# A change to a kernel

A Trainium2 kernel in raw Bass. Each change is traced through the code before it is run; then its result is given, and at the end why.

## The inputs

From the reference program:

~~~python
D_MODEL = 1024
BATCH = 1
SEQ = 256
DEPTH = 2
HEAD_DIM = 64
BLOCK = 128
EPS = 1e-6
DIL_PAIRS = ((128, 1), (512, 4), (2048, 16))
DIL_SLOTS = 6
A_HEADS = 18
A_WIDTH = A_HEADS * HEAD_DIM
A_OUT = DIL_SLOTS * HEAD_DIM
SSD_INNER = 2 * D_MODEL
SSD_HEADDIM = 64
SSD_HEADS = SSD_INNER // SSD_HEADDIM
SSD_GROUPS = 8
SSD_HPG = SSD_HEADS // SSD_GROUPS
SSD_STATE = 128
SSD_CONV = 4
SSD_CHUNK = 128
SSD_CONV_DIM = SSD_INNER + 2 * SSD_GROUPS * SSD_STATE
SB_HEADS = 18
SB_WIDTH = SB_HEADS * HEAD_DIM
N_BRANCHES = 3
IN_SPLITS = (A_WIDTH, A_WIDTH, A_WIDTH, SB_WIDTH, SB_WIDTH, SB_WIDTH,
             SSD_INNER, SSD_CONV_DIM, SSD_HEADS, N_BRANCHES * D_MODEL)
IN_WIDTH = 3 * A_WIDTH + 3 * SB_WIDTH + SSD_INNER + SSD_CONV_DIM + SSD_HEADS + N_BRANCHES * D_MODEL
PEER_HEADS = 8
PEER_NKEYS = 128
PEER_EXPERTS = PEER_NKEYS * PEER_NKEYS
PEER_DKEY = 128
PEER_TOPK = 16
PEER_TOKEN_BLOCK = 128
kernel_name = 'hybrid_dilated_ssd_stickbreak_peer'
def setup_inputs(seed: int = 0) -> dict:
    key = jax.random.key(seed)
    ks = jax.random.split(key, 20)
    def nrm(k, shape, scale):
        return jax.random.normal(k, shape, jnp.float32) * scale
    dt0 = jnp.exp(jax.random.uniform(ks[5], (DEPTH, SSD_HEADS), jnp.float32)
                  * (math.log(0.1) - math.log(0.001)) + math.log(0.001))
    return {
        'x': nrm(ks[0], (BATCH, SEQ, D_MODEL), 1.0),
        'norm_mix_g': 1.0 + nrm(ks[1], (DEPTH, D_MODEL), 0.02),
        'w_in': nrm(ks[2], (DEPTH, D_MODEL, IN_WIDTH), D_MODEL ** -0.5),
        'conv_w': nrm(ks[3], (DEPTH, SSD_CONV, SSD_CONV_DIM), SSD_CONV ** -0.5),
        'conv_b': nrm(ks[4], (DEPTH, SSD_CONV_DIM), 0.02),
        'dt_bias': dt0 + jnp.log(-jnp.expm1(-dt0)),
        'a_log': jnp.log(jax.random.uniform(ks[6], (DEPTH, SSD_HEADS), jnp.float32, 1.0, 16.0)),
        'd_skip': 1.0 + nrm(ks[7], (DEPTH, SSD_HEADS), 0.02),
        'ssd_norm_g': 1.0 + nrm(ks[8], (DEPTH, SSD_INNER), 0.02),
        'w_branch_a': nrm(ks[9], (DEPTH, A_OUT, D_MODEL), A_OUT ** -0.5),
        'w_branch_b': nrm(ks[10], (DEPTH, SSD_INNER, D_MODEL), SSD_INNER ** -0.5),
        'w_branch_c': nrm(ks[11], (DEPTH, SB_WIDTH, D_MODEL), SB_WIDTH ** -0.5),
        'w_out': nrm(ks[12], (DEPTH, D_MODEL, D_MODEL), D_MODEL ** -0.5),
        'norm_ffn_g': 1.0 + nrm(ks[13], (DEPTH, D_MODEL), 0.02),
        'peer_w_query': nrm(ks[14], (DEPTH, D_MODEL, PEER_HEADS * 2 * PEER_DKEY), D_MODEL ** -0.5),
        'peer_sub_keys': nrm(ks[15], (DEPTH, PEER_HEADS, 2, PEER_NKEYS, PEER_DKEY), PEER_DKEY ** -0.5),
        'peer_down': nrm(ks[16], (DEPTH, PEER_EXPERTS, D_MODEL), D_MODEL ** -0.5),
        'peer_up': nrm(ks[17], (DEPTH, PEER_EXPERTS, D_MODEL), PEER_HEADS ** -0.5),
        'final_norm_g': 1.0 + nrm(ks[18], (D_MODEL,), 0.02),
    }
def setup_inputs(seed=0):
    import zlib
    import numpy as np
    out = dict(_drawn_inputs(seed))
    spreads = {}
    factors = {}
    for name, (base, spread) in spreads.items():
        noise = np.random.default_rng([zlib.crc32(name.encode()), seed]).standard_normal(out[name].shape)
        drawn = base * np.exp(spread * noise) if base else spread * noise
        out[name] = jnp.asarray(drawn.astype(out[name].dtype))
    for name, factor in factors.items():
        out[name] = (out[name] * factor).astype(out[name].dtype)
    return out
~~~

## The kernel

This version passes the check below. Parts that the changes do not touch are left out, as marked.

~~~python
from contextlib import ExitStack
import numpy as np
import concourse.bass as bass
from concourse import mybir
F32 = mybir.dt.float32
F32R = mybir.dt.float32r
BF16 = mybir.dt.bfloat16
U32 = mybir.dt.uint32
ALU = mybir.AluOpType
ACT = mybir.ActivationFunctionType
AX = mybir.AxisListType
P = 128
LAYERS, SEQ, D = 2, 256, 1024
TT = SEQ // P
KD = D // P
HD = 64
A_HEADS, A_SLOTS, A_GROUPS = 18, 6, 3
DILATION = (1, 4, 16)
A_W, C_W, A_OUT = A_HEADS * HD, 18 * HD, A_SLOTS * HD
C_HEADS = 18
SSD_IN, GROUPS, HPG, NSTATE = 2048, 8, 4, 128
SSD_H = GROUPS * HPG
CONV = SSD_IN + 2 * GROUPS * NSTATE
KEYS, TOPK, RH = 128, 16, 8
EPS = 1e-6
NEG = -3.0e38
RING = 4
CW = 512
V_CH, QK_CH, X_CH, Z_CH, G_CH = 5, 9, 8, 4, 6
C_V, C_QK = 0, V_CH
C_X = C_QK + QK_CH
C_Z = C_X + X_CH
C_G = C_Z + Z_CH
CHUNKS = C_G + G_CH
U_C = 4 * CHUNKS
U_B = U_C + 2 * (C_W + A_OUT) // (2 * P)
U_O = U_B + 2 * SSD_IN // (2 * P)
U_Q = U_O + KD
U_K = (U_Q + 8, U_Q + 17)
FIRST = KEYS // 2
U_E = U_K[1] + 1
U_U = U_E + FIRST
U_S = U_U + FIRST
UNITS = U_E + 2 * KEYS
LOW_POOL = U_K[0]
LOW_MIXED = (U_U + FIRST // 2 + RING) // RING * RING
AHEAD, GATE_EXP = 32, 28
HOT = 4
BANK_TOKENS = CW // FIRST
BATCHES, GROUPS_OF_ROUTES = SEQ // HOT, SEQ // BANK_TOKENS
assert GROUPS_OF_ROUTES == FIRST - AHEAD == FIRST // 2 and BANK_TOKENS == 2 * HOT
V_COLS = 2 * A_W + SSD_H
def chunk_of_stream(c):
    return 4 * c if c < CHUNKS else U_Q + 4 * (c - CHUNKS) + (c >= CHUNKS + 2)
def slot_units(slot):
    return len(range(slot, UNITS, RING))
# ... lines 57 to 64 stand in the diff
        order[a0 + 4 + 4 * j].append(("a_mix", j))
    for j in range(A_SLOTS):
        order[a0 + 4 * j].append(("a_score", j))
    c0 = a0 + 4 * A_SLOTS + 1
    for p in range(C_HEADS // 2):
        order[c0 + 2 + 4 * p].append(("c_sum", p))
        order[c0 + 4 + 4 * p].append(("c_mix", p))
    for p in range(C_HEADS // 2):
        order[c0 + 4 * p].append(("c_score", p))
# ... lines 74 to 90 stand in the diff
    order[U_O + 1].append(("turn_merged", 1))
    order[U_K[0]].append(("key_scores", 0))
    for i in range(4):
        order[U_K[0] + 2 + 2 * i].append(("top_keys", i))
# ... lines 95 to 100 stand in the diff
        def at(name, shape, offset, dtype=F32):
            return nc.alloc_sbuf_tensor_at(name, [P, *shape], dtype, offset=base + 4 * offset)
        fence = ctx.enter_context(nc.sbuf_tensor("fence", [P, 53200], F32))
# ... lines 104 to 107 left out
        w_hi = at("w_hi", [RING, 1024], 10240, F32R)
        w_lo = at("w_lo", [RING, 1024], 14336, F32R)
# ... lines 110 to 118 left out
        xt = at("xt", [32, SEQ], ar + 13888)
# ... lines 120 to 161 left out
        q_hi = at("q_hi", [16, SEQ], ar + 16384, F32R)
        q_lo = at("q_lo", [16, SEQ], ar + 16384 + 4096, F32R)
        sc = at("sc", [TT, 16, KEYS], ar)
# ... lines 165 to 172 left out
        pick = at("pick", [3, TT, RH, TOPK], tk + 3072)
# ... lines 174 to 189 left out
        pp = ctx.enter_context(nc.psum_tensor("pp", [P, 4, 512], F32))
        pm = ctx.enter_context(nc.psum_tensor("pm", [P, 4, 512], F32))
        class Signal:
            def __init__(self, name, per_layer, start=0):
                self.sem = ctx.enter_context(nc.semaphore(name))
                self.per, self.start = per_layer, start
            def at(self, l, n):
                return l * self.per + (n + self.start)
        sg_raw = [Signal(f"raw_landed{s}", 16 * slot_units(s)) for s in range(RING)]
        sg_hi = Signal("high_ready", UNITS, 1)
        sg_lo = [Signal(f"low_ready{s}", slot_units(s), 1) for s in range(RING)]
        sg_used = Signal("unit_used", UNITS, 1)
        sg_sq, sg_root, sg_rstd, sg_xn = (Signal(n, 4) for n in ("squares", "roots", "rstd_ready", "xn_ready"))
        sg_turn, sg_hh, sg_hl = Signal("xn_turned", 16), Signal("h_high", 32), Signal("h_low", 32)
        sg_ev, sg_cv, sg_xs, sg_ql = Signal("chunk_out", 28), Signal("conv_step", 128), Signal("conv_silu", 4), Signal("query_low", 4)
        sg_dt, sg_dta, sg_dtp = Signal("dt_vector", 4), Signal("dt_scalar", 5), Signal("dt_sums", 1)
        sg_as, sg_ab, sg_am, sg_ae, sg_ar = Signal("a_scores", 18), Signal("a_biased", 18), Signal("a_max", 6), Signal("a_exp", 6), Signal("a_scaled", 12)
        sg_at, sg_ap, sg_apv, sg_ay = Signal("a_turned", 18), Signal("a_turned_out", 18), Signal("a_mixed", 6), Signal("a_out", 6)
        sg_cz, sg_cl, sg_csp, sg_cc = Signal("c_scores", 18), Signal("c_log", 54), Signal("c_softplus", 18), Signal("c_summed", 18)
        sg_cw, sg_cpv, sg_cy = Signal("c_weights", 18), Signal("c_mixed", 9), Signal("c_out", 9)
        sg_sr, sg_s1, sg_sgm, sg_se, sg_sb = Signal("s_steps", 16), Signal("s_turned", 16), Signal("s_segments", 16), Signal("s_decay", 16), Signal("s_bt_out", 8)
        sg_sc, sg_sx, sg_sm, sg_s2, sg_st, sg_sd = Signal("s_cb_out", 16), Signal("s_inputs", 16), Signal("s_masked", 16), Signal("s_products", 16), Signal("s_state_out", 8), Signal("s_sum", 48)
        sg_yh, sg_yl = Signal("y_high", 3), Signal("y_low", 3)
        sg_bq, sg_br, sg_bt, sg_bh, sg_bl = Signal("b_squares", 3), Signal("b_rstd", 1), Signal("b_turned", 16), Signal("b_high", 16), Signal("b_low", 16)
# ... lines 214 to 220 stand in the diff
        sg_hot, sg_rt, sg_free = Signal("one_hots", 2 * BATCHES), Signal("routes", 2 * BATCHES, 2), Signal("route_banks_free", 2 * GROUPS_OF_ROUTES, 2)
        sg_ge, sg_gl = Signal("gelu", KEYS), Signal("weighted", 3 * FIRST)
        sg_wm, sg_gh, sg_gw = Signal("hidden_weighted", FIRST // 4), Signal("hidden_high", FIRST), Signal("hidden_low", FIRST)
# ... lines 224 to 227 left out
        sg_mix = Signal("mix_constants", 48)
        s_fin = ctx.enter_context(nc.semaphore("final_step"))
        s_fina = ctx.enter_context(nc.semaphore("final_scalar"))
        s_out = ctx.enter_context(nc.semaphore("out_stored"))
        s_fg = ctx.enter_context(nc.semaphore("final_g_landed"))
        def merges(n):
# ... lines 234 to 239 stand in the diff
        def down_v(j):
            return 0 if j == 0 else 2 * j - 1
        def up_v(j):
# ... lines 243 to 245 left out
        def _(sp):
# ... lines 247 to 250 left out
            with sp.Fori(0, LAYERS) as l:
# ... lines 252 to 254 left out
                with sp.Fori(1, UNITS // RING) as i:
# ... lines 256 to 265 left out
        def _(pool):
            pool.wait_ge(s_x, 16)
            with pool.Fori(0, LAYERS) as l:
# ... lines 269 to 273 left out
                def low(s, hi_count):
                    pool.wait_ge(sg_hi.sem, sg_hi.at(l, hi_count))
                    pool.tensor_tensor(w_lo[:, s, :], raw[:, s, :], w_hi[:, s, :].bitcast(F32), ALU.subtract).then_inc(sg_lo[s].sem, 1)
# ... lines 277 to 294 left out
        def _(pe):
            pe.sem_inc(sg_used.sem, sg_used.start)
            pe.sem_inc(sg_rt.sem, sg_rt.start)
            pe.wait_ge(s_init, INIT)
            with pe.Fori(0, LAYERS) as l:
                def wait(sig, n):
                    pe.wait_ge(sig.sem, sig.at(l, n))
                def transpose(dst, src):
                    return pe.transpose(dst, src, ident[0:src.shape[0], 0:src.shape[0]])
                def unit_ready(u):
                    wait(sg_lo[u % RING], u // RING + 1)
                def chunk_unit_fm(c, q, rhs_hi, rhs_lo):
# ... lines 307 to 309 left out
                    for s in range(2):
                        for m in range(4):
                            dst = pp[:, 2 * pair + m // 2, SEQ * (m % 2):SEQ * (m % 2 + 1)]
                            col = slice(CW * s + P * m, CW * s + P * (m + 1))
# ... lines 314 to 318 left out
                    last.then_inc(sg_used.sem, 1)
                def chunk_unit_tm(c, q):
# ... lines 321 to 323 left out
                    for s in range(2):
                        k = 2 * q + s
                        col = slice(CW * s, CW * (s + 1))
                        for t in range(TT):
                            tok = slice(P * t, P * (t + 1))
                            dst = pp[:, 2 * pair + t, :]
# ... lines 330 to 332 left out
                    last.then_inc(sg_used.sem, 1)
                def pair_free(c):
# ... lines 335 to 345 left out
                    else:
                        wait(sg_ql, b - CHUNKS + 1)
                def half_slab(u, s, k, lhs_hi, lhs_lo, pair, tiles=range(TT), start=False, stop=False):
                    col = slice(CW * s, CW * (s + 1))
                    for t in tiles:
                        tok = slice(P * t, P * (t + 1))
                        dst = pp[:, 2 * pair + t, :]
# ... lines 353 to 364 left out
                def dt_sums(_n):
                    wait(sg_mix, 48)
                    wait(sg_dt, 3)
                    pe.matmul(pm[:, 3, 0:SSD_H], lower, da[:, 1, :], start=True, stop=True)
                    pe.matmul(pm[:, 3, SSD_H:2 * SSD_H], upper, da[:, 0, :], start=True, stop=True).then_inc(sg_dtp.sem, 1)
                def a_score(j):
                    wait(sg_ev, C_QK + 5)
                    for g in range(A_GROUPS):
# ... lines 373 to 376 left out
                        tile, part, _ = a_head(j, g)
# ... lines 378 to 381 left out
                def a_turn(j):
# ... lines 383 to 387 left out
                def a_mix(j):
# ... lines 389 to 393 left out
                    part = HD * (j % 2)
                    dst = pm[part:part + HD, 3, :]
                    for g in range(A_GROUPS):
                        _, _, col = a_head(j, g)
# ... lines 398 to 400 left out
                def c_score(p):
# ... lines 402 to 419 left out
                def c_mix(p):
# ... lines 421 to 423 left out
                    for i in range(2):
                        dst = pm[HD * i:HD * (i + 1), 2, :]
                        col = A_W + HD * (2 * p + i)
# ... lines 427 to 429 left out
                def ssd(n):
                    if n < 2 * GROUPS:
                        g, t = n // 2, n % 2
                        tok = slice(P * t, P * (t + 1))
                        wait(sg_xs, 4)
# ... lines 435 to 454 left out
                    if n >= 1:
# ... lines 456 to 471 left out
                        else:
                            last = pe.matmul(pm[:, 3, 256:512], xt[:, 24 + g, P:SEQ], s_state[:].rearrange("p h d -> p (h d)"), start=True, stop=True)
# ... lines 474 to 481 left out
                def turn_merged(h):
                    wait(sg_mt, merges(4 + h))
                    wait(sg_bl, 16)
                    for b in (2 * h, 2 * h + 1):
                        for k in (2 * b, 2 * b + 1):
# ... lines 487 to 493 stand in the diff
                    for name, arg in ORDER[u]:
                        if name in steps:
                            steps[name](arg)
                turn_x(0, 0)
                turn_x(0, 1)
                for c in range(CHUNKS):
                    pair_free(c)
                    for q in range(4):
                        if c == 0:
                            wait(sg_hl, 8 + 2 * q + 2)
                        if C_QK <= c < C_Z:
# ... lines 505 to 511 left out
                for u in range(U_C, U_B):
                    half, q = divmod(u - U_C, slabs // 2)
# ... lines 514 to 530 left out
                    last.then_inc(sg_used.sem, 1)
                    between(u)
                for u in range(U_B, U_O):
# ... lines 534 to 541 left out
                    last.then_inc(sg_used.sem, 1)
# ... lines 543 to 551 left out
                for u in range(U_O, U_O + 4):
                    if (u - U_O) % 2 == 0:
                        wait(sg_mt, merges(4 + (u - U_O) // 2))
                    out_unit(u, range(TT)).then_inc(sg_used.sem, 1)
# ... lines 556 to 558 left out
                last.then_inc(sg_t0.sem, 1)
                for u in range(U_O + 4, U_Q):
                    out_unit(u, [1]).then_inc(sg_used.sem, 1)
# ... lines 562 to 581 stand in the diff
                        if c == CHUNKS:
                            wait(sg_hl, 24 + 2 * q + 2)
# ... lines 584 to 590 stand in the diff
                        if midway and k == KD // 2:
                            midway()
                        col = slice(P * k, P * (k + 1))
                        wh, wl = w_hi[:, slot, col], w_lo[:, slot, col]
                        dst = pm[:, bank, 0:SEQ]
                        pe.matmul(dst, wh, h_hi[:, k, :], start=(k == 0), stop=False)
                        pe.matmul(dst, wh, h_lo[:, k, :], start=False, stop=False)
                        last = pe.matmul(dst, wl, h_hi[:, k, :], start=False, stop=(k == KD - 1))
                    last.then_inc(sg_used.sem, 1)
                def up_tile(slot, t, lhs_hi, lhs_lo, stop=False):
                    tok = slice(P * t, P * (t + 1))
                    for half in range(2):
                        col = slice(CW * half, CW * (half + 1))
                        dst = pp[:, 2 * t + half, :]
                        pe.matmul(dst, lhs_hi[:, tok], w_hi[:, slot, col], start=False, stop=False, skip_group_check=True)
                        pe.matmul(dst, lhs_hi[:, tok], w_lo[:, slot, col], start=False, stop=False, skip_group_check=True)
                        last = pe.matmul(dst, lhs_lo[:, tok], w_hi[:, slot, col], start=False, stop=stop, skip_group_check=True)
                    return last
                def up(slot, turn, lhs_hi, lhs_lo, midway=None):
# ... lines 610 to 614 left out
                    last.then_inc(sg_used.sem, 1)
                def routes(half, n, bank, b):
                    if b == 0:
                        pe.wait_ge(sg_free.sem, sg_free.at(l, n + (GROUPS_OF_ROUTES * half - 1)))
                    pe.wait_ge(sg_hot.sem, sg_hot.at(l, 2 * n + (BATCHES * half + b + 1)))
                    for r in range(HOT):
                        c = FIRST * (HOT * b + r)
# ... lines 622 to 633 stand in the diff
                last.then_inc(sg_xj.sem, 1)
# ... lines 635 to 648 stand in the diff
                    for r in range(RING):
                        n = RING * i + (r - AHEAD)
                        routes(0, n, r % 2, 0)
                        first_down(i, r, midway=lambda: routes(0, n, r % 2, 1))
                def first_up(i, r, midway=None):
                    pe.wait_ge(sg_gw.sem, sg_gw.at(l, RING * i + (r + 1)))
                    up((U_U + r) % RING, i + ((U_U + r) // RING + 1), g_hi[:, r % 2, :], g_lo[:, r % 2, :], midway=midway)
                with pe.Fori(0, FIRST // RING // 2) as i:
                    for r in range(RING):
                        first_up(i, r)
                with pe.Fori(FIRST // RING // 2, FIRST // RING) as i:
                    for r in range(RING):
                        n = RING * i + (r - FIRST // 2)
                        routes(1, n, r % 2, 0)
                        first_up(i, r, midway=lambda: routes(1, n, r % 2, 1))
                def other_down(i, v, j, bank):
                    pe.wait_ge(sg_ge.sem, sg_ge.at(l, j + (FIRST - 1)))
# ... lines 666 to 676 left out
                for t in range(TT):
                    for j in (FIRST - 2, FIRST - 1):
# ... lines 679 to 683 left out
                        if t == 1:
                            last.then_inc(sg_used.sem, 1)
# ... lines 686 to 688 left out
        def _(act):
# ... lines 690 to 693 left out
            with act.Fori(0, LAYERS) as l:
                def wait(sig, n):
                    act.wait_ge(sig.sem, sig.at(l, n))
                def high(u):
                    act.wait_ge(sg_raw[u % RING].sem, sg_raw[u % RING].at(l, 16 * (u // RING + 1)))
                    wait(sg_used, max(u - RING + 1, 0))
                    act.activation(w_hi[:, u % RING, :], raw[:, u % RING, :], ACT.Copy).then_inc(sg_hi.sem, 1)
# ... lines 701 to 712 left out
                def norm(n):
                    first = 0 if n == 0 else U_Q
# ... lines 715 to 723 left out
                def evacuate(c):
                    if C_X <= c < C_Z:
                        return
                    wait(sg_used, chunk_of_stream(c) + 4)
                    pair = 2 * (c % 2)
                    for b in range(2):
                        src = pp[:, pair + b, :]
                        if c < C_QK:
                            w = min(CW, V_COLS - CW * c)
                            last = act.activation(v[:, b, CW * c:CW * c + w], src[:, 0:w], ACT.Copy)
                        elif c < C_X:
                            first = 4 * (c - C_QK) + 2 * b
                            for m in (0, 1):
                                is_q = (first + m) // 9 % 2 == 0
                                last = act.activation(qk[:, first + m, :], src[:, SEQ * m:SEQ * (m + 1)], ACT.Copy,
                                                      scale=HD ** -0.5 if is_q else 1.0)
                        elif c < C_G:
                            last = act.activation(z[:, b, CW * (c - C_Z):CW * (c - C_Z + 1)], src, ACT.Silu)
                        elif c < CHUNKS:
                            last = act.activation(gates[:, b, CW * (c - C_G):CW * (c - C_G + 1)], src, ACT.Sigmoid)
                        else:
                            tile = 4 * (c - CHUNKS) + 2 * b
# ... lines 746 to 755 stand in the diff
                    wait(sg_dt, 1)
                    act.activation(dtt[:], dt[:], ACT.Abs).then_inc(sg_dta.sem, 1)
                    wait(sg_dta, 2)
# ... lines 759 to 764 stand in the diff
                    wait(sg_am, j + 1)
                    act.activation(a_p[:, :, 0:P], a_p[:, :, 0:P], ACT.Exp, bias=stat[:, 4:5], accum_out=stat[:, 6:7])
                    act.activation(a_p[:, :, P:3 * P], a_p[:, :, P:3 * P], ACT.Exp, bias=stat[:, 5:6], accum_out=stat[:, 7:8]).then_inc(sg_ae.sem, 1)
                def a_turn(j):
                    if j >= 1:
                        wait(sg_apv, j)
                    for g in range(A_GROUPS):
                        wait(sg_at, 3 * j + g + 1)
                        act.activation(a_pt[:, g, :], pm[:, g, 0:384], ACT.Copy).then_inc(sg_ap.sem, 1)
                def a_mix(j):
                    wait(sg_apv, j + 1)
                    row = slice(HD * (j % 2), HD * (j % 2) + HD)
                    act.activation(yt[row, j // 2, :], pm[row, 3, 0:SEQ], ACT.Copy).then_inc(sg_ay.sem, 1)
                def c_score(p):
# ... lines 779 to 798 left out
                def ssd(n):
                    if n < 2 * GROUPS:
                        t = n % 2
                        if t == 0:
# ... lines 803 to 805 left out
                            act.activation(s_bt[:], pm[:, 0, 384:512], ACT.Copy).then_inc(sg_sb.sem, 1)
# ... lines 807 to 810 left out
                    if n >= 1 and (n - 1) % 2 == 0:
                        wait(sg_s2, n)
                        act.activation(s_state[:].rearrange("p h d -> p (h d)"), pm[:, 3, 256:512], ACT.Copy).then_inc(sg_st.sem, 1)
                def split_y(i):
# ... lines 815 to 818 left out
                    act.activation(yt_hi[:, 4 * i:4 * i + 4, :], yt[:, 4 * i:4 * i + 4, :], ACT.Copy).then_inc(sg_yh.sem, 1)
                def ssd_norm(_n):
# ... lines 821 to 825 left out
                def turn_b(k):
                    wait(sg_bt, k + 1)
                    act.activation(yb_hi[:, k, :], pm[:, k % 4, 0:SEQ], ACT.Copy,
                                   scale=fmp[:, bass.ds(l, 1), 176 + k]).then_inc(sg_bh.sem, 1)
                def turn_merged(h):
                    for k in range(4 * h, 4 * h + 4):
# ... lines 832 to 851 stand in the diff
                def expert_high(v, i=0):
                    slot = v % RING
                    act.wait_ge(sg_raw[slot].sem, sg_raw[slot].at(l, i * 16 + 16 * (v // RING + 1)))
                    act.wait_ge(sg_used.sem, sg_used.at(l, RING * i + (v - RING + 1)))
                    act.activation(w_hi[:, slot, :], raw[:, slot, :], ACT.Copy).then_inc(sg_hi.sem, 1)
                def first_down(i, r):
                    act.wait_ge(sg_used.sem, sg_used.at(l, RING * i + (U_E + r + 1)))
                    act.activation(hid[:, bass.ds(RING * i + r, 1), :].rearrange("p o t -> p (o t)"), pm[:, r % 2, 0:SEQ], ACT.Gelu).then_inc(sg_ge.sem, 1)
                    expert_high(U_E + r + RING, i)
                def routes(half, n, bank):
                    act.wait_ge(sg_rt.sem, sg_rt.at(l, 2 * n + (BATCHES * half + 2)))
                    act.activation(route[:, :, bass.ds(BANK_TOKENS * n, BANK_TOKENS)], pm[:, 2 + bank, :].rearrange("p (t j) -> p j t", j=FIRST), ACT.Copy).then_inc(sg_free.sem, 1)
                with act.Fori(0, GATE_EXP // RING) as i:
                    for r in range(RING):
                        first_down(i, r)
                wait(sg_tk, n_tk - 12 - 4)
                act.activation(pick[:, 2], pick[:, 2], ACT.Exp).then_inc(sg_gx.sem, 1)
                with act.Fori(GATE_EXP // RING, AHEAD // RING) as i:
                    for r in range(RING):
                        first_down(i, r)
                with act.Fori(AHEAD // RING, FIRST // RING) as i:
                    for r in range(RING):
                        routes(0, RING * i + (r - AHEAD), r % 2)
                        first_down(i, r)
                def hidden_high(i, r):
# ... lines 877 to 885 stand in the diff
                    for r in range(RING):
# ... lines 887 to 894 stand in the diff
                def gelu(i, v, buf):
                    act.wait_ge(sg_used.sem, sg_used.at(l, RING * i + (U_S + v + 1)))
                    act.activation(g_act[:, buf, :], pm[:, buf, 0:SEQ], ACT.Gelu).then_inc(sg_ge.sem, 1)
# ... lines 898 to 902 left out
                with act.Fori(1, FIRST // 2 - 1) as i:
# ... lines 904 to 917 left out
        def _(dve):
# ... lines 919 to 925 left out
            with dve.Fori(0, LAYERS) as l:
                def wait(sig, n):
                    dve.wait_ge(sig.sem, sig.at(l, n))
                def low(u):
                    wait(sg_hi, u + 1)
                    dve.tensor_tensor(w_lo[:, u % RING, :], raw[:, u % RING, :], w_hi[:, u % RING, :].bitcast(F32), ALU.subtract).then_inc(sg_lo[u % RING].sem, 1)
# ... lines 932 to 941 left out
                def add_x(n, t):
                    if t == 0:
                        wait(sg_t0, n + 1)
                    else:
                        wait(sg_used, U_Q if n == 0 else UNITS)
                    if n == 0:
                        for half in range(2):
                            part = x[:, t, CW * half:CW * (half + 1)]
                            last = dve.tensor_tensor(part, part, pp[:, 2 * half + t, :], ALU.add)
                        last.then_inc(sg_xa.sem, 1)
                    else:
                        dve.tensor_copy(x[:, t, :], pp[:, 2 * t:2 * t + 2, :].rearrange("p a n -> p (a n)")).then_inc(sg_xa.sem, 1)
                def norm(n):
                    first = 0 if n == 0 else U_Q
# ... lines 956 to 969 left out
                def evacuate(c):
                    if c >= CHUNKS:
                        wait(sg_ev, c - X_CH + 1)
                        for b in range(2):
                            tile = 4 * (c - CHUNKS) + 2 * b
                            last = dve.tensor_tensor(q_lo[:, tile:tile + 2, :].rearrange("p a t -> p (a t)"), pp[:, 2 * (c % 2) + b, :],
                                                     q_hi[:, tile:tile + 2, :].rearrange("p a t -> p (a t)").bitcast(F32), ALU.subtract)
                        last.then_inc(sg_ql.sem, 1)
                    if not C_X <= c < C_Z:
                        return
                    wait(sg_used, 4 * c + 4)
                    for tap in range(4):
                        for m in range(4):
                            ch = 4 * (c - C_X) + m
                            src = pp[:, 2 * (c % 2) + m // 2, SEQ * (m % 2):SEQ * (m % 2 + 1)]
                            wk = fmp[:, bass.ds(l, 1), 16 + 4 * ch + 3 - tap]
                            if tap == 0:
                                ins = dve.tensor_scalar(xt[:, ch, :], src, wk, fmp[:, bass.ds(l, 1), 144 + ch], ALU.mult, ALU.add)
                            else:
                                wait(sg_cv, 16 * (c - C_X) + 4 * (tap - 1) + m + 1)
                                ins = dve.scalar_tensor_tensor(xt[:, ch, tap:SEQ], src[:, 0:SEQ - tap], wk, xt[:, ch, tap:SEQ], ALU.mult, ALU.add)
                            ins.then_inc(sg_cv.sem, 1)
                def dt_vector(_n):
                    wait(sg_ev, V_CH)
                    wait(sg_mix, 48)
                    dve.tensor_tensor(dt[:], v[:, :, 2 * A_W:V_COLS], rows[:, 0:32].unsqueeze(1).broadcast_to([P, TT, SSD_H]), ALU.add).then_inc(sg_dt.sem, 1)
                    wait(sg_dta, 4)
# ... lines 997 to 1002 stand in the diff
                    for g in range(A_GROUPS):
                        wait(sg_as, 3 * j + g + 1)
                        if j >= 1 and g == 0:
# ... lines 1006 to 1015 left out
                def c_score(p):
# ... lines 1017 to 1019 left out
                def c_mix(p):
# ... lines 1021 to 1032 left out
                def ssd(n):
# ... lines 1034 to 1078 left out
                def merge(n):
# ... lines 1080 to 1084 left out
                    elif branch == 0:
                        wait(sg_used, U_C + (6, 12)[half])
                    else:
                        wait(sg_used, U_B + 8 * half + 8)
# ... lines 1089 to 1092 left out
                    part = slice(CW * half, CW * (half + 1))
                    for t in range(TT):
                        gate = gates[:, t, D * branch + CW * half:D * branch + CW * (half + 1)]
                        dst = merged[:, t, part] if branch == 2 else mtmp[:, t, :]
# ... lines 1097 to 1101 left out
                    if branch != 2:
                        for t in range(TT):
                            wait(sg_mt, merges(n - 1) + 1 + t)
                            dve.tensor_tensor(merged[:, t, part], merged[:, t, part], mtmp[:, t, :], ALU.add).then_inc(sg_mt.sem, 1)
                def ssd_norm(_n):
# ... lines 1107 to 1117 left out
                def after(n):
                    dve.wait_ge(sg_tk.sem, sg_tk.at(l, n))
                    dve.sem_inc(s_apart)
                def step(ins):
                    made[0] += 1
                    ins.then_inc(sg_tk.sem, 1)
                    return made[0]
                def top16(rows_of_four):
                    firsts = [step(dve.max(val[:, 0:8], values)) for values, _, val, _ in rows_of_four]
                    seconds = []
                    for i, (values, scratch, val, _) in enumerate(rows_of_four):
                        if i % 2 == 0:
                            after(firsts[i + 1])
                        seconds.append(step(dve.match_replace(scratch, val[:, 0:8], values, NEG)))
                    thirds = []
                    for i, (_, scratch, val, _) in enumerate(rows_of_four):
                        if i % 2 == 0:
                            after(seconds[i + 1])
                        thirds.append(step(dve.max(val[:, 8:16], scratch)))
                    for values, _, val, idx in rows_of_four:
                        step(dve.max_index(idx[:, 0:8], val[:, 0:8], values))
                    after(thirds[-1])
# ... lines 1140 to 1159 stand in the diff
                for i in range(4, 8):
                    top_keys(i)
                after(made[0])
# ... lines 1163 to 1177 left out
                pg = pick[:, 2].rearrange("p t h k -> p (t h) k")
# ... lines 1179 to 1202 left out
                wait(sg_ix, 1)
# ... lines 1204 to 1206 left out
                for part in range(3):
                    wait(sg_ixe, 1 if part == 0 else 3 + 2 * part)
                    dve.tensor_copy(gate_p[:, part, :], gate_t[:, part, :]).then_inc(sg_ixe.sem, 1)
                    if part < 2:
                        wait(sg_ixe, 4 + 2 * part)
                        dve.tensor_tensor(gate_t[:, part + 1, :], gate_t[:, part, :], gate_p[:, part, :], ALU.subtract).then_inc(sg_ixe.sem, 1)
# ... lines 1213 to 1215 left out
                def one_hots(half, n, buf):
                    dve.wait_ge(sg_rt.sem, sg_rt.at(l, n + (BATCHES * half - 1)))
                    tok = bass.ds(HOT * n, HOT)
# ... lines 1219 to 1222 left out
                    dve.tensor_tensor(hot_e[:, buf], ks.unsqueeze(1).broadcast_to([P, HOT, FIRST]), each(place_t[:, 1, tok], FIRST), ALU.is_equal).then_inc(sg_hc.sem, 1)
                    dve.tensor_tensor(hot_r[:, buf], iota_b[:].unsqueeze(1).broadcast_to([P, HOT, KEYS]), each(place_t[:, 0, tok], KEYS), ALU.is_equal)
                    dve.wait_ge(sg_hc.sem, sg_hc.at(l, n + (BATCHES * half + 1)))
                    dve.tensor_tensor(hot_c[:, buf], hot_e[:, buf].unsqueeze(1).broadcast_to(cols), gate_p[:, :, tok].unsqueeze(3).broadcast_to(cols), ALU.mult).then_inc(sg_hot.sem, 1)
                with dve.Fori(0, BATCHES // 4) as i:
                    for r in range(4):
# ... lines 1229 to 1234 stand in the diff
                    dve.wait_ge(sg_gh.sem, sg_gh.at(l, RING * i + (r + 1)))
# ... lines 1236 to 1242 stand in the diff
                        if r % 2 == 0:
                            weigh_four(2 * i + r // 2)
                        hidden_low(i, r)
                with dve.Fori(FIRST // RING // 2, FIRST // RING) as i:
# ... lines 1247 to 1249 left out
                def weigh(j, buf):
                    dve.wait_ge(sg_ge.sem, sg_ge.at(l, j + (FIRST + 1)))
# ... lines 1252 to 1257 left out
                def expert_low(v, i=0):
                    s = v % RING
                    dve.wait_ge(sg_hi.sem, sg_hi.at(l, RING * i + (v + 1)))
                    dve.tensor_tensor(w_lo[:, s, :], raw[:, s, :], w_hi[:, s, :].bitcast(F32), ALU.subtract).then_inc(sg_lo[s].sem, 1)
# ... lines 1262 to 1323 left out
        for t0, s0 in ((0, 0), (P, 0), (P, P)):
# ... lines 1325 to 1331 left out
def kernel(x, norm_mix_g, w_in, conv_w, conv_b, dt_bias, a_log, d_skip, ssd_norm_g, w_branch_a, w_branch_b,
# ... lines 1333 to 1359 left out
    args = [nc.dram_tensor(n, a.shape, mybir.dt.from_np(a.dtype), kind="ExternalInput").ap() for n, a in arrays.items()]
    args.append(nc.dram_tensor("trunk_out", (SEQ, D), F32, kind="ExternalOutput").ap())
# ... lines 1362 to 1364 left out
~~~

## The check

Each version is built for the chip and then run in the instruction-level simulator with its race detector on. The run must end, and the outputs must be finite and agree with the reference within bounds. A version can fail by a data race, a semaphore race, a deadlock, NaN or inf, wrong values, a read of memory that it has not written, or a refusal by the build. The simulator fills memory that was never written with NaN and refuses most reads of bytes that still belong to an earlier tile.

## Change 1, to the kernel above

~~~diff
--- before.py
+++ after.py
@@ -57,8 +57,9 @@
 def make_order():
     order = {u: [] for u in range(UNITS)}
     for c in range(CHUNKS + 4):
-        order[chunk_of_stream(c) + 3].append(("evacuate", c))
+        order[chunk_of_stream(c) + 3].append(("evacuate" if c < CHUNKS else "query_out", c))
     order[23].append(("dt", 0))
+    order[26].append(("dt_sums", 0))
     a0 = 4 * (C_QK + 5) + 1
     for j in range(A_SLOTS):
         order[a0 + 2 + 4 * j].append(("a_turn", j))
@@ -74,17 +75,17 @@
     s0 = 4 * C_G
     assert c0 + 4 * (C_HEADS // 2) < s0
     for n in range(2 * GROUPS):
-        order[s0 + 2 * n].append(("ssd", n))
-    order[s0 + 4 * GROUPS].append(("ssd", 2 * GROUPS))
+        order[s0 + 1 + 2 * n].append(("ssd", n))
+    order[s0 + 1 + 4 * GROUPS].append(("ssd", 2 * GROUPS))
     for i in range(3):
         order[s0 + 1 + 2 * i].append(("split_y", i))
     order[U_C + 4].append(("merge", 0))
     order[U_C + 5].append(("merge", 1))
     order[U_C + 10].append(("merge", 2))
     order[U_C + 11].append(("merge", 3))
-    order[U_C + 9].append(("ssd_norm", 0))
     for k in range(16):
         order[U_C + 10 + k // 2].append(("turn_b", k))
+    order[U_B + 5].append(("ssd_norm", 0))
     order[U_B + 7].append(("merge", 4))
     order[U_B + 9].append(("turn_merged", 0))
     order[U_B + 15].append(("merge", 5))
@@ -95,6 +96,7 @@
     order[U_K[1]].append(("key_scores", 1))
     return order
 ORDER = make_order()
+URGENT = ("merge", "query_out")
 def build_trunk(nc, x_in, stream, fm_params, row_params, mix_f32, mix_bf16, ident_in, iota_in, final_g, out):
     with ExitStack() as ctx:
         base = 16512
@@ -214,7 +216,7 @@
         sg_cd, sg_mt = Signal("c_half_done", 2), Signal("merge_step", 20)
         sg_mtt, sg_mh, sg_ml, sg_xa = Signal("merged_turned", 4), Signal("merged_high", 8), Signal("merged_low", 8), Signal("x_added", 4, 2)
         sg_t0 = Signal("first_tile_summed", 2)
-        sg_kv = Signal("key_scores_out", 4)
+        sg_kh, sg_kv = Signal("half_the_key_scores", 2), Signal("key_scores_out", 8)
         n_tk = 5 * 32 + 1 + 2 * (1 + 5 * 8) + 3 + 12 + 4
         sg_tk, sg_gx, sg_ix, sg_ixe = Signal("retrieval_step", n_tk), Signal("gate_exp", 1), Signal("picks_turned", 1), Signal("picks_out", 8)
         sg_xj, sg_hc = Signal("x_joined", 1), Signal("hot_columns", 2 * BATCHES)
@@ -234,6 +236,9 @@
             return (2, 6, 8, 12, 16, 20)[n]
         def final_of(n):
             return 6 * (n // 2) + (2 if n % 2 == 0 else 6)
+        def score_bank(n, t):
+            banks, first = ((pm, 0), (pm, 2), (pm, 2), (pp, 0))[n]
+            return banks[:, first + t, :]
         def a_head(j, g):
             h = g * A_SLOTS + j
             return h // 2, HD * (h % 2), HD * h
@@ -487,7 +492,7 @@
                             for t in range(TT):
                                 last = transpose(pm[:, b, SEQ * (k % 2) + P * t:SEQ * (k % 2) + P * (t + 1)], merged[:, t, P * k:P * (k + 1)])
                         last.then_inc(sg_mtt.sem, 1)
-                steps = {"dt": dt_sums, "a_score": a_score, "a_turn": a_turn, "a_mix": a_mix,
+                steps = {"dt_sums": dt_sums, "a_score": a_score, "a_turn": a_turn, "a_mix": a_mix,
                          "c_score": c_score, "c_sum": c_sum, "c_mix": c_mix, "ssd": ssd, "turn_b": turn_b,
                          "turn_merged": turn_merged}
                 def between(u):
@@ -562,20 +567,23 @@
                     if u == U_Q - 2:
                         turn_x(1, 0)
                 turn_x(1, 1)
-                def key_scores(b, banks):
+                def key_scores(b):
                     u = U_K[b]
                     unit_ready(u)
-                    wait(sg_ql, 2 * b + 2)
-                    for t in range(TT):
-                        tok = slice(P * t, P * (t + 1))
-                        for i in range(8):
+                    for part in range(2):
+                        wait(sg_ql, 2 * b + part + 1)
+                        if b == 1 and part == 0:
+                            wait(sg_kv, 4)
+                        for i in range(4 * part, 4 * part + 4):
                             hc = 8 * b + i
                             col = slice(P * i, P * (i + 1))
-                            dst = banks[:, 2 * t + i // 4, P * (i % 4):P * (i % 4 + 1)]
-                            pe.matmul(dst, q_hi[:, hc, tok], w_hi[:, u % RING, col], start=True, stop=False)
-                            pe.matmul(dst, q_hi[:, hc, tok], w_lo[:, u % RING, col], start=False, stop=False)
-                            last = pe.matmul(dst, q_lo[:, hc, tok], w_hi[:, u % RING, col], start=False, stop=True)
-                    last.then_inc(sg_used.sem, 1)
+                            for t in range(TT):
+                                tok = slice(P * t, P * (t + 1))
+                                dst = score_bank(2 * b + part, t)[:, P * (i % 4):P * (i % 4 + 1)]
+                                pe.matmul(dst, q_hi[:, hc, tok], w_hi[:, u % RING, col], start=True, stop=False)
+                                pe.matmul(dst, q_hi[:, hc, tok], w_lo[:, u % RING, col], start=False, stop=False)
+                                last = pe.matmul(dst, q_lo[:, hc, tok], w_hi[:, u % RING, col], start=False, stop=True)
+                        last.then_inc((sg_kh if part == 0 else sg_used).sem, 1)
                 for c in range(CHUNKS, CHUNKS + 4):
                     pair_free(c)
                     for q in range(4):
@@ -584,7 +592,7 @@
                         chunk_unit_fm(c, q, h_hi, h_lo)
                         between(chunk_of_stream(c) + q)
                     if c % 2 == 1:
-                        key_scores((c - CHUNKS) // 2, pm if c == CHUNKS + 1 else pp)
+                        key_scores((c - CHUNKS) // 2)
                 def down(slot, turn, bank, midway=None):
                     pe.wait_ge(sg_lo[slot].sem, sg_lo[slot].at(l, turn))
                     for k in range(KD):
@@ -622,12 +630,11 @@
                         for part in range(3):
                             last = pe.matmul(pm[:, 2 + bank, c:c + FIRST], hot_r[:, b, r, :], hot_c[:, b, part, r, :], start=(part == 0), stop=(part == 2))
                     last.then_inc(sg_rt.sem, 1)
-                wait(sg_kv, 2)
                 for j in range(RING):
                     if j >= 2:
                         wait(sg_ge, j - 1)
                     down((U_E + j) % RING, (U_E + j) // RING + 1, j % 2)
-                wait(sg_kv, 4)
+                wait(sg_kv, 8)
                 for t in range(TT):
                     for half in range(2):
                         last = pe.matmul(pp[:, 2 * t + half, :], ident[:], x[:, t, CW * half:CW * (half + 1)], start=True, stop=False, skip_group_check=True)
@@ -635,14 +642,17 @@
                 def first_down(i, r, midway=None):
                     pe.wait_ge(sg_ge.sem, sg_ge.at(l, RING * i + (r - 1)))
                     down((U_E + r) % RING, i + ((U_E + r) // RING + 1), r % 2, midway)
-                with pe.Fori(1, AHEAD // RING) as i:
+                with pe.Fori(1, AHEAD // RING - 1) as i:
                     for r in range(RING):
                         first_down(i, r)
-                wait(sg_tk, n_tk)
-                for i in range(3):
-                    for t in range(TT):
-                        last = transpose(pm[:, 2 + i // 2, SEQ * (i % 2) + P * t:SEQ * (i % 2) + P * (t + 1)], pick[:, i, t].rearrange("p h k -> p (h k)"))
-                last.then_inc(sg_ix.sem, 1)
+                for r in range(RING):
+                    if r == RING - 1:
+                        wait(sg_tk, n_tk)
+                        for i in range(3):
+                            for t in range(TT):
+                                last = transpose(pm[:, 2 + i // 2, SEQ * (i % 2) + P * t:SEQ * (i % 2) + P * (t + 1)], pick[:, i, t].rearrange("p h k -> p (h k)"))
+                        last.then_inc(sg_ix.sem, 1)
+                    first_down(AHEAD // RING - 1, r)
                 wait(sg_ixe, 2)
                 pe.sem_inc(s_apart)
                 with pe.Fori(AHEAD // RING, FIRST // RING) as i:
@@ -746,10 +756,10 @@
                             last = act.activation(q_hi[:, tile:tile + 2, :].rearrange("p a t -> p (a t)"), src, ACT.Copy)
                     last.then_inc(sg_ev.sem, 1)
                     if C_Z <= c < C_G:
-                        i = c - C_Z
                         wait(sg_cv, 128)
-                        q = xt[:, 8 * i:8 * i + 8, :]
-                        act.activation(q, q, ACT.Silu).then_inc(sg_xs.sem, 1)
+                        for i in ((0,), (1,), (2, 3), ())[c - C_Z]:
+                            q = xt[:, 8 * i:8 * i + 8, :]
+                            act.activation(q, q, ACT.Silu).then_inc(sg_xs.sem, 1)
                 def dt_scalar(_n):
                     wait(sg_mix, 48)
                     act.activation(ea[:], rows[:, 32:64], ACT.Exp).then_inc(sg_dta.sem, 1)
@@ -759,6 +769,7 @@
                     act.activation(dtt[:], dtt[:], ACT.Exp, scale=-1.0).then_inc(sg_dta.sem, 1)
                     wait(sg_dta, 3)
                     act.activation(dtt[:], dtt[:], ACT.Ln, bias=1.0).then_inc(sg_dta.sem, 1)
+                def dt_sums(_n):
                     wait(sg_dtp, 1)
                     act.activation(ed[:].rearrange("p a h -> p (a h)"), pm[:, 3, 0:64], ACT.Exp).then_inc(sg_dta.sem, 1)
                 def a_score(j):
@@ -832,20 +843,26 @@
                         wait(sg_mtt, k // 2 + 1)
                         act.activation(m_hi[:, k, :], pm[:, k // 2, SEQ * (k % 2):SEQ * (k % 2 + 1)], ACT.Copy).then_inc(sg_mh.sem, 1)
                 def key_scores(b):
-                    banks = pm if b == 0 else pp
-                    wait(sg_used, U_K[b] + 1)
-                    for t in range(TT):
-                        act.activation(sc[:, t, 8 * b:8 * b + 8, :].rearrange("p a n -> p (a n)"),
-                                       banks[:, 2 * t:2 * t + 2, :].rearrange("p a n -> p (a n)"), ACT.Copy).then_inc(sg_kv.sem, 1)
-                steps = {"evacuate": evacuate, "dt": dt_scalar, "a_score": a_score, "a_turn": a_turn, "a_mix": a_mix,
+                    for part in range(2):
+                        if part == 0:
+                            wait(sg_kh, b + 1)
+                        else:
+                            wait(sg_used, U_K[b] + 1)
+                        for t in range(TT):
+                            sets = slice(8 * b + 4 * part, 8 * b + 4 * part + 4)
+                            act.activation(sc[:, t, sets, :].rearrange("p a n -> p (a n)"), score_bank(2 * b + part, t), ACT.Copy).then_inc(sg_kv.sem, 1)
+                steps = {"evacuate": evacuate, "dt": dt_scalar, "dt_sums": dt_sums, "query_out": evacuate, "a_score": a_score, "a_turn": a_turn, "a_mix": a_mix,
                          "c_score": c_score, "c_sum": c_sum, "ssd": ssd, "split_y": split_y, "ssd_norm": ssd_norm,
                          "turn_b": turn_b, "turn_merged": turn_merged, "key_scores": key_scores}
                 norm(0)
                 for u in range(U_E):
+                    for name, arg in ORDER[u]:
+                        if name in steps and name in URGENT:
+                            steps[name](arg)
                     if not U_O + 4 <= u < U_Q:
                         high(u + RING)
                     for name, arg in ORDER[u]:
-                        if name in steps:
+                        if name in steps and name not in URGENT:
                             steps[name](arg)
                     if u == U_Q - 1:
                         norm(1)
@@ -877,9 +894,11 @@
                     act.wait_ge(sg_wm.sem, sg_wm.at(l, i + (r // RING + 1)))
                     act.wait_ge(sg_used.sem, sg_used.at(l, RING * i + (U_U + r - 1)))
                     act.activation(g_hi[:, r % 2, :], hid[:, bass.ds(RING * i + r, 1), :].rearrange("p o t -> p (o t)"), ACT.Copy).then_inc(sg_gh.sem, 1)
-                def first_up(i, r, last=False):
+                def first_up(i, r, last=False, n=None):
                     if not last:
                         hidden_high(i, r + 1)
+                    if n is not None:
+                        routes(1, n, r % 2)
                     expert_high(U_U + r + RING, i)
                 hidden_high(0, 0)
                 with act.Fori(0, FIRST // RING // 2) as i:
@@ -887,8 +906,7 @@
                         first_up(i, r)
                 def ups_with_routes(i, last):
                     for r in range(RING):
-                        routes(1, RING * i + (r - FIRST // 2), r % 2)
-                        first_up(i, r, last and r == RING - 1)
+                        first_up(i, r, last and r == RING - 1, RING * i + (r - FIRST // 2))
                 with act.Fori(FIRST // RING // 2, FIRST // RING - 1) as i:
                     ups_with_routes(i, False)
                 ups_with_routes(FIRST // RING - 1, True)
@@ -997,6 +1015,7 @@
                     dve.scalar_tensor_tensor(dt[:], dt[:], 0.0, dtt[:], ALU.max, ALU.add).then_inc(sg_dt.sem, 1)
                     wait(sg_dt, 2)
                     dve.scalar_tensor_tensor(da[:], dt[:], -1.0, ea[:].unsqueeze(1).broadcast_to([P, TT, SSD_H]), ALU.mult, ALU.mult).then_inc(sg_dt.sem, 1)
+                def dt_sums(_n):
                     wait(sg_dta, 5)
                     dve.tensor_tensor(dtd[:], dt[:, 0, :], ed[:, 1, :], ALU.mult).then_inc(sg_dt.sem, 1)
                 def a_score(j):
@@ -1140,20 +1159,23 @@
                     for _, scratch, val, idx in rows_of_four:
                         step(dve.max_index(idx[:, 8:16], val[:, 8:16], scratch))
                 def top_keys(n):
-                    b, t = n // 4, n // 2 % 2
-                    wait(sg_kv, 2 * b + t + 1)
+                    t = n % 2
+                    wait(sg_kv, n + 1)
                     dve.sem_inc(s_apart)
-                    sets = range(8 * b + 4 * (n % 2), 8 * b + 4 * (n % 2) + 4)
+                    sets = range(4 * (n // 2), 4 * (n // 2) + 4)
                     top16([(sc[:, t, hc, :], tkt[:, hc % 4, 0:KEYS], t_val[:, t, hc // 2, hc % 2], t_idx[:, t, hc // 2, hc % 2]) for hc in sets])
-                steps = {"evacuate": evacuate, "dt": dt_vector, "a_score": a_score, "c_score": c_score, "c_mix": c_mix,
+                steps = {"evacuate": evacuate, "dt": dt_vector, "dt_sums": dt_sums, "query_out": evacuate, "a_score": a_score, "c_score": c_score, "c_mix": c_mix,
                          "ssd": ssd, "split_y": split_y, "merge": merge, "ssd_norm": ssd_norm, "turn_b": turn_b,
                          "turn_merged": turn_merged, "top_keys": top_keys}
                 norm(0)
                 for u in range(U_E):
+                    for name, arg in ORDER[u]:
+                        if name in steps and name in URGENT:
+                            steps[name](arg)
                     if u + RING < LOW_POOL and not U_O + 4 <= u < U_Q:
                         low(u + RING)
                     for name, arg in ORDER[u]:
-                        if name in steps:
+                        if name in steps and name not in URGENT:
                             steps[name](arg)
                     if u == U_Q - 1:
                         norm(1)
@@ -1229,6 +1251,7 @@
                         one_hots(0, 4 * i + r, r % 2)
                 def weigh_four(n):
                     cols = bass.ds(4 * n, 4)
+                    dve.wait_ge(sg_ge.sem, sg_ge.at(l, 4 * n + 4))
                     dve.tensor_tensor(hid[:, cols, :].rearrange("p a t -> p (a t)"), hid[:, cols, :].rearrange("p a t -> p (a t)"),
                                       route[:, cols, :].rearrange("p a t -> p (a t)"), ALU.mult).then_inc(sg_wm.sem, 1)
                 def hidden_low(i, r):
@@ -1236,7 +1259,6 @@
                     dve.tensor_tensor(g_lo[:, r % 2, :], hid[:, bass.ds(RING * i + r, 1), :].rearrange("p o t -> p (o t)"),
                                       g_hi[:, r % 2, :].bitcast(F32), ALU.subtract).then_inc(sg_gw.sem, 1)
                 wait(sg_free, GROUPS_OF_ROUTES)
-                wait(sg_ge, FIRST)
                 dve.sem_inc(s_apart)
                 with dve.Fori(0, FIRST // RING // 2) as i:
                     for r in range(RING):
~~~

### Trace

1. The hunks, in order.
 - Order: chunks 32..35 become "query_out"; "dt_sums" is added at 26; every ssd step moves one unit later; ssd_norm moves from `U_C + 9` to `U_B + 5`.
 - `URGENT`: names run before high/low.
 - Signals: `sg_kh` (2 per layer) is new, and `sg_kv` grows to 8. `score_bank` picks pm or pp banks.
 - PE: key_scores is split in two parts, `wait(sg_kv, 2)` is gone, and the pick transposes move before down 31.
 - ACT: silu of xt is regrouped, dt_sums split off, key_scores goes by parts, and second-half hidden_high runs before routes.
 - DVE: dt_sums, top_keys mapping, urgent pass, and a `sg_ge` wait inside weigh_four in place of `wait(sg_ge, FIRST)`.

2. Numbers: C_QK=5, C_X=14, C_Z=22, C_G=26, CHUNKS=32, U_C=128, U_B=140, U_O=156, U_Q=164, U_K=(172,181), U_E=182, U_U=246, U_S=310. Query evacuations stand at 167, 171, 176, 180.

3. dt. At 23 DVE adds (`sg_dt` 1), ACT takes `sg_dta` to 4, and DVE reaches `sg_dt` 3. PE at 26 waits `sg_dt` 3 and writes pm bank 3; ACT waits `sg_dtp` 1 and writes `ed` (`sg_dta` 5); DVE waits 5, making `sg_dt` 4. Totals still match 4, 5 and 1. Can a later PE write hit pm bank 3 early? a0=41, so a_mix(0) is at 45. It comes after turned copies that ACT makes after its dt_sums in its strict FIFO, so the read is finished.

4. Silu of xt: chunks 22, 23, 24, 25 do i = (0), (1), (2,3), (). That is four increments of `sg_xs`, all after `wait(sg_cv, 128)`. DVE's last conv is at 87 and chunk 22 leaves at 91. ssd waits `sg_xs` 4 at 105, with the last silu at 99. Every quarter is covered once.

5. ssd order. Formerly ssd(0)@104, split_y(0)@105, ssd(1)@106. Now ssd(0) and split_y(0) share 105 in that order, then ssd(1) and split_y(1) at 107. Their relative order is unchanged. evacuate(26)@107 now precedes ssd(1) on ACT; it waits used 108, and PE reaches that count before its own between(107). No circle. At the tail, merge(0)@132 and merge(1)@133 now precede ssd(14)@133 on DVE. merge(1) waits used 134, which PE posts before between(133), and needs only ssd(13)@131 behind it. ssd(16)@137 still precedes turn_b(0)@138.

6. ssd_norm at 145, after turn_b(14) and (15) there. Do the turned values need the rstd? ACT's turn_b scales by `fmp[:, ..., 176 + k]`, a per-channel gain, while rstd is per token and can be applied on the token-major merge. merge(4) is at 147, after 145. The bodies of ssd_norm and PE turn_b are left out, so a wait on `sg_br` there, or a scratch output lying over `yb_hi`, cannot be excluded. No printed line shows either; this stays a residual risk.

7. Urgent steps. DVE merge(4)@147 waits used 148 before low(151). PE unit 147 needs low 147, made at u=143. merge(3)@139 waits 140; low 139 came at 135. query_out(32)@167 waits used 168; high 167 and low 167 belong to the section before 164, and unit 168 was split at 164. ACT query_out(34)@176 waits used 177; high(176) was done at 172. The delayed split is always four units ahead, so nothing waits on itself.

8. key_scores(0) on PE. Part 0 waits `sg_ql` 1, reads hc 0..3 (chunk 32) and writes pm 0,1. Part 1 waits `sg_ql` 2, reads hc 4..7 and writes pm 2,3. ACT at 172 first runs high(176), which waits used 173, hence part 1. Does part 1 need ACT's score copies? For b=0 it has no `sg_kv` wait, so no cycle. pm held the turned x before; chunk 32 waited for `sg_hl` 32, so those reads are over.

9. key_scores(1). Part 0 waits `sg_ql` 3 and `sg_kv` 4, then overwrites pm 2,3. ACT's four increments at 172 finish both pm pairs, so the banks are free. Part 1 waits `sg_ql` 4 and writes pp 0,1, whose chunk 34 reads ended at `sg_ql` 3. Each i runs three matmuls to the end in one bank before moving to the other t, so a `start` clears no open group. The removed `wait(sg_kv, 2)` protected pm 0,1 against the first downs; the count 4 above is stronger. `wait(sg_kv, 8)` precedes the x matmuls into pp and the later use of pm 2,3.

10. Counts: `sg_kh` 1+1=2, `sg_kv` 4+4=8, and `sg_used` still one per unit. For top_keys, increment number is 4b+2part+t+1. n=0: t 0, sets 0..3, kv 1. n=3: t 1, sets 4..7, kv 4. n=7: t 1, sets 12..15, kv 8. That matches ACT's slice `8 * b + 4 * part`. Steps stay 20 for each of eight calls, 160 in all.

11. PE downs: four, then i=1..6, then i=7 unrolled, giving 32. first_down(7,2) waits ge 29, which needs ACT's first gelu after the gate exp. ACT waits there for `n_tk - 16`, and the printed DVE code needs no later PE work for it. At r=3 PE waits `n_tk`; its last 16 steps need only `sg_gx`, already posted. The transposes fill pm 2,3 while down 31 writes pm 1. Routes still follow `wait(sg_ixe, 2)`. `first_down(AHEAD // RING - 1, r)` passes an int, legal in the same arithmetic.

12. ACT second half: hidden_high(i,r+1) waits used U_U+4i+r, so up(r-1) is finished and g_hi buffer (r+1)%2 is free. Does up(r-1) need a route copy still ahead of ACT? PE routes(n) waits free n+31, meaning copies through n-2; for up(r-1) that is two copies before n of r-1, already issued. Then routes(1,n) follows. The last step of the last trip (r=3) skips hidden_high but keeps routes. Thirty-two copies remain.

13. weigh_four(n) touches hid columns 4n..4n+3 and waits ge 4n+4. n=0 waits 4, n=7 waits 32, n=15 waits 64. hidden_low writes g_lo only after `sg_gh`, and ACT posts that after gelu 64, so the removed wait left no uncovered write. `wait(sg_free, GROUPS_OF_ROUTES)` keeps route complete.

14. Weighing. No printed access is left unordered, no count disagrees and no wait cycle appears. The riskiest new access is key_scores(1) part 0 overwriting pm 2,3, closed by `wait(sg_kv, 4)`. The chief doubt is the unseen ssd_norm body after its move. The forecast is a pass.

Verdict before the run: it passes the check (chance of passing: 80 in 100).

### Result

The version passed the check.

## Why change 1 passed

A near version failed with a data race:

~~~text
PsumBankConflict: PSUM bank conflict (core 0): Activation READ(pp) and the earlier PE WRITE(pp) both use PSUM bank 2, partitions 0-31, and nothing orders them: the earlier instruction is PE instruction #3737 and engine Activation is only synchronized with PE instructions through #3720.
Prior Instruction I-5202 :  PE Matmult out=[dt.float32@pp_set+1280:[[2048, 128], [1, 128]]] in=[dt.float32r@w_lo_54_set+1280:[[4096, 128], [1, 128]], dt.float32r@q_hi_97_set+2688:[[4096, 128], [1, 128]]] start_tensor_calc=False stop_tensor_calc=False tile_size=(128, 128) tile_position=(0, 0) 
[cut]
~~~

From that version to this one (the hunks that bear on the fault; 3 others are left out):

~~~diff
--- before.py
+++ after.py
@@ -237,4 +237,7 @@
         def final_of(n):
             return 6 * (n // 2) + (2 if n % 2 == 0 else 6)
+        def score_bank(n, t):
+            banks, first = ((pm, 0), (pm, 2), (pm, 2), (pp, 0))[n]
+            return banks[:, first + t, :]
         def a_head(j, g):
             h = g * A_SLOTS + j
@@ -565,9 +568,11 @@
                         turn_x(1, 0)
                 turn_x(1, 1)
-                def key_scores(b, banks):
+                def key_scores(b):
                     u = U_K[b]
                     unit_ready(u)
                     for part in range(2):
                         wait(sg_ql, 2 * b + part + 1)
+                        if b == 1 and part == 0:
+                            wait(sg_kv, 4)
                         for i in range(4 * part, 4 * part + 4):
                             hc = 8 * b + i
@@ -575,5 +580,5 @@
                             for t in range(TT):
                                 tok = slice(P * t, P * (t + 1))
-                                dst = banks[:, 2 * t + part, P * (i % 4):P * (i % 4 + 1)]
+                                dst = score_bank(2 * b + part, t)[:, P * (i % 4):P * (i % 4 + 1)]
                                 pe.matmul(dst, q_hi[:, hc, tok], w_hi[:, u % RING, col], start=True, stop=False)
                                 pe.matmul(dst, q_hi[:, hc, tok], w_lo[:, u % RING, col], start=False, stop=False)
@@ -848,5 +851,5 @@
                         for t in range(TT):
                             sets = slice(8 * b + 4 * part, 8 * b + 4 * part + 4)
-                            act.activation(sc[:, t, sets, :].rearrange("p a n -> p (a n)"), banks[:, 2 * t + part, :], ACT.Copy).then_inc(sg_kv.sem, 1)
+                            act.activation(sc[:, t, sets, :].rearrange("p a n -> p (a n)"), score_bank(2 * b + part, t), ACT.Copy).then_inc(sg_kv.sem, 1)
                 steps = {"evacuate": evacuate, "dt": dt_scalar, "dt_sums": dt_sums, "query_out": evacuate, "a_score": a_score, "a_turn": a_turn, "a_mix": a_mix,
                          "c_score": c_score, "c_sum": c_sum, "ssd": ssd, "split_y": split_y, "ssd_norm": ssd_norm,
~~~

Splitting the second key-score pass lets PE start it early. Part 0 of b=1 waits only for `sg_ql` 3, so chunk 34 is drained, but chunk 35 still sits in pp banks 2 and 3. In the near version, `dst` was `banks[:, 2 * t + part, ...]`, so part 0 with t=1 wrote pp bank 2.

The message names that write. `pp_set+1280` is bank 2, column 256; `q_hi_97_set+2688` is hc 10, token tile 1; `w_lo_54_set+1280` is slot 1, column 256. That is i=2, t=1, the 17th matmul of the part, and 3720+17=3737. The Activation read is likely `evacuate(35)`, ordered only after chunk 35's last matmul.

Here `score_bank` sends part 0 to pm 2 and 3. `wait(sg_kv, 4)` holds PE until ACT has copied the b=0 scores out of pm. Part 1 goes to pp 0 and 1, drained at `sg_ql` 3, and itself waits for `sg_ql` 4. The near run shows what the bank map prevents; this map without `wait(sg_kv, 4)` is not run.

The rule comes from the message and the PSUM page of the Trainium skill: two engines on one bank and quadrant must be ordered.

On a chip. No chip run of this version is shown, and a pass in the simulator leaves that open.

The trace in hindsight. The forecast was right. Step 9 decided it: part 0 goes to pm 2 and 3 behind `sg_kv` 4, part 1 to pp 0 and 1, drained by `sg_ql` 3. It did not mention that chunk 35 is unread in pp 2 and 3, the reason for that map. Step 6 left the `ssd_norm` body open, and the pass settles that for the simulator. Step 7's placing of unit 167's split and step 11's claim that the last 16 steps "need only `sg_gx`" rested on left-out lines.

To carry over. When a PE pass is split so that its first part starts after an earlier semaphore count, list which PSUM banks that count has drained, and check each part's destination banks against the chunks other engines have yet to read.
